# A change to a kernel

A Trainium2 kernel in raw Bass. Each change is traced through the code before it is run; then its result is given, and at the end why.

## The inputs

From the reference program:

~~~python
D_MODEL = 2048
BATCH = 1
SEQ = 128
DEPTH = 1
DEC_BATCH = 1
DEC_SEQ = 256
PAST_LEN = 128
GRID_W = 64
HEAD_DIM = 128
Q_BLOCK = 128
EPS = 1e-6
ROPE_THETA = 10000.0
DA_HEADS = 4
DA_DH = HEAD_DIM // 2
LRU_WIDTH = 512
LRU_BLOCKS = 4
LRU_BS = LRU_WIDTH // LRU_BLOCKS
LRU_C = 8.0
CONV_W = 4
CONV_LEFT = 2
NA_HEADS = 4
NA_ROWS = 8
NA_COLS = 16
GQA_Q_HEADS = 4
GQA_KV_HEADS = 2
IN_SPLITS = (DA_HEADS * HEAD_DIM, DA_HEADS * HEAD_DIM, DA_HEADS * HEAD_DIM,
             LRU_WIDTH, LRU_WIDTH,
             NA_HEADS * HEAD_DIM, NA_HEADS * HEAD_DIM, NA_HEADS * HEAD_DIM,
             GQA_Q_HEADS * HEAD_DIM, GQA_KV_HEADS * HEAD_DIM, GQA_KV_HEADS * HEAD_DIM)
IN_WIDTH = sum(IN_SPLITS)
MIX_WIDTH = DA_HEADS * HEAD_DIM + LRU_WIDTH + NA_HEADS * HEAD_DIM + GQA_Q_HEADS * HEAD_DIM
FFN_HIDDEN = ((8 * D_MODEL // 3 + 255) // 256) * 256
kernel_name = "hybrid_diffusion_parallel_heads_step"
~~~

The reference program's inputs, by name, type and shape:

~~~text
x_prompt: float32 [1, 128, 2048]
x_sample: float32 [1, 256, 2048]
cache_diff_kv: float32 [1, 1, 2, 128, 4, 128]
state_rglru: float32 [1, 1, 2, 512]
cache_na_kv: float32 [1, 1, 2, 128, 4, 128]
cache_gqa_kv: float32 [1, 1, 2, 128, 2, 128]
c: float32 [1, 2048]
c_ctx: float32 [2048]
w_mod: float32 [1, 2048, 12288]
b_mod: float32 [1, 12288]
norm_g: float32 [1, 4, 2048]
w_in: float32 [1, 2048, 5120]
diff_lambda_w: float32 [1, 4, 64]
lru_conv_w: float32 [1, 4, 512]
lru_conv_b: float32 [1, 512]
lru_gate_w: float32 [1, 2, 2, 4, 128, 128]
lru_gate_b: float32 [1, 2, 2, 512]
lru_lambda: float32 [1, 2, 512]
na_rpb: float32 [1, 4, 15, 31]
gqa_qk_g: float32 [1, 2, 128]
w_out: float32 [1, 2048, 2048]
w_ffn_in: float32 [1, 2048, 11264]
w_ffn_out: float32 [1, 5632, 2048]
~~~

## The kernel

This version passes the check below. Parts that the changes do not touch are left out, as marked.

~~~python
from contextlib import ExitStack
import numpy as np
import concourse.bass as bass
from concourse import mybir
F32 = mybir.dt.float32
F32R = mybir.dt.float32r
ALU = mybir.AluOpType
ACT = mybir.ActivationFunctionType
AX_X = mybir.AxisListType.X
P = 128
D = 2048
CTX, LAT = 128, 256
TB = (CTX + LAT) // P
T = CTX + LAT
KD = D // P
NC = 512
KG = 4
HD = 128
IN_W = 5120
IN_N = IN_W // NC
FFN = 5632
FFN_N = FFN // NC
FK = FFN // P
MOD_N = 6 * D // NC
EPS = 1e-6
LAM_INIT = 0.8 - 0.6 * 1.0
# ... lines 27 to 30 left out
RING = 2
HK = KG // 2
KH = KD // 2
KG2 = FK // KG
EARLY = 4
IN_STEPS = IN_N * KG
OUT_N = D // NC
OUT_KG = [1, 3, 0, 2]
STEPS = IN_STEPS + OUT_N * KG
# ... lines 40 to 64 left out
PLAN = tile_plan()
N_TILES = len(PLAN)
TILE = {key: t for t, key in enumerate(PLAN)}
# ... lines 68 to 73 left out
SH_M, SC_M, G_M, SH_F, SC_F, G_F = (KD * j for j in range(6))
# ... lines 75 to 90 left out
        for tb in range(TB):
# ... lines 92 to 122 left out
def build(nc, wst, xt_d, x_p, x_s, cdiff, state, cna, cgqa, c, c_ctx, b_mod, norm_g, lam_w, conv_w,
# ... lines 124 to 130 left out
    H0 = HI0 + RING * KG * NC * 4
    U0 = H0 + 2 * KD * T * 4
    P0 = U0 + FK * T * 4
    def at(name, shape, off, dt=F32):
        return nc.alloc_sbuf_tensor_at(name, shape, dt, offset=base + off)
    x_sb = at("x_sb", [P, TB, D], X0)
# ... lines 137 to 153 left out
    nabias = at("nabias", [P, 4, 2, 4, GRID_W], U0 + 12288)
    kvC = at("kvC", [P, 2, 512], U0 + 20480)
    rows_st = at("rows_st", [8, P], X0 + 15872)
    raw = at("raw", [P, RAW, KG, NC], RW0)
    whi = at("whi", [P, 2 * RING, HK * NC], HI0, F32R)
    wlo = at("wlo", [P, 2 * RAW, HK * NC], RW0, F32R)
    h_hi = at("h_hi", [P, KD, T], H0, F32R)
    h_lo = at("h_lo", [P, KD, T], H0 + KD * T * 4, F32R)
    j_hi = [at(f"j_hi{s}", [P, KG, T], H0 + s * 12288, F32R) for s in range(2)]
# ... lines 163 to 173 stand in the diff
    rows2 = at("rows2", [P, P], U0 + 57856)
    silu = at("silu", [P, 2, 2, KD], U0 + 58368)
    U = at("U", [P, IN_N, TB, NC], U0)
    pool_t = at("pool_t", [P, 768], U0 + 61440)
    gw = at("gw", [P, 4, P], U0 + 64512)
    y1 = [at(f"y1_{n}", [P, TB, NC], off) for n, off in enumerate((U0, U0 + 61440, U0 + 6144, U0 + 36864))]
    y1p = y1[0:3] + [at("y1p_3", [P, TB, NC], X0 + 16384)]
    h3T = at("h3T", [P, FK, T], U0)
    ident = at("ident", [P, P], P0)
# ... lines 183 to 187 left out
    modrow = at("modrow", [P, NC], P0 + 3072)
    diag = at("diag", [P, KG, P], P0 + 3072)
    smalls = at("smalls", [P, 184], P0 + 5120)
    sm_at = [0]
    def small(name, n):
# ... lines 193 to 199 stand in the diff
    neglam, lamt = small("neglam", 1), small("lamt", 4)
    ssA, rsA = small("ssA", 12), small("rsA", 12)
    nds, negh = small("nds", 18), small("negh", 18)
    mxt, negm, psm, prc, cfa = small("mxt", 4), small("negm", 4), small("psm", 8), small("prc", 8), small("cfa", 1)
    spt = small("spt", 32)
    NG, CW, CB, GB, LL, ST = 0, 64, 80, 84, 100, 108
    with ExitStack() as ctx:
        ps = [ctx.enter_context(nc.psum_tensor(f"ps{b}", [P, NC], F32)) for b in range(8)]
        sem = lambda name: ctx.enter_context(nc.semaphore(name))
        raw_in = [sem(f"raw_in{s}") for s in range(RAW)]
        w_hi, w_lo, w_used, m_used = sem("w_hi"), sem("w_lo"), sem("w_used"), sem("m_used")
        par_in, par2_in, x_in, tab_in = sem("par_in"), sem("par2_in"), sem("x_in"), sem("tab_in")
        xp_zero = sem("xp_zero")
        sp_a, sp_e = sem("sp_a"), sem("sp_e")
        par_t, par_cp = sem("par_t"), sem("par_cp")
        silu_t, stat_ok = sem("silu_t"), sem("stat_ok")
        sq_done, rs_done, xn_done = sem("sq_done"), sem("rs_done"), sem("xn_done")
        sq_sum, ms_ps, ms_ok, dg3_ok, rb_ps = sem("sq_sum"), sem("ms_ps"), sem("ms_ok"), sem("dg3_ok"), sem("rb_ps")
        xt_ps = sem("xt_ps")
        h_f, h_hs, h_ls = sem("h_f"), sem("h_hs"), sem("h_ls")
        stat_z, mod_row, mod_tr = sem("stat_z"), sem("mod_row"), sem("mod_tr")
        mod_col, acc_ps, part_a, part_d, u_done, y_done = (sem(n) for n in ("mod_col", "acc_ps", "part_a", "part_d", "u_done", "y_done"))
        l_setup, gw_in = sem("l_setup"), sem("gw_in")
        l_tr, l_xp, l_xc = sem("l_tr"), sem("l_xp"), sem("l_xc")
        l_gate, l_tanh, l_q, l_a, l_tq = sem("l_gate"), sem("l_tanh"), sem("l_q"), sem("l_a"), sem("l_tq")
        l_s, l_mu = sem("l_s"), sem("l_mu")
        l_g1, l_g2, l_gg, l_y = sem("l_g1"), sem("l_g2"), sem("l_gg"), sem("l_y")
        dch, pch = sem("dch"), sem("pch")
        rpb_w, bias_in, bias_ok, nd_sq = sem("rpb_w"), sem("bias_in"), sem("bias_ok"), sem("nd_sq")
        kvd_in, kva_in, kvc_in = sem("kvd_in"), sem("kva_in"), sem("kvc_in")
        lam_p, lam_e, lam_ok = sem("lam_p"), sem("lam_e"), sem("lam_ok")
        rope_ok, mb_hi, mb_lo = sem("rope_ok"), sem("mb_hi"), sem("mb_lo")
        st_t, st_cp = sem("st_t"), sem("st_cp")
        sc_ps, mx, ex, pr = sem("sc_ps"), sem("mx"), sem("ex"), sem("pr")
        t_ps, t_cp, pv_ps, o_ev = sem("t_ps"), sem("t_cp"), sem("pv_ps"), sem("o_ev")
# ... lines 235 to 241 stand in the diff
        stored = sem("stored")
        block = ctx.enter_context(nc.Block())
        def u1(tb, col, w):
            return U[:, col // NC, tb, col % NC:col % NC + w]
        def u3(col, w):
            return U[:, col // NC, :, col % NC:col % NC + w]
# ... lines 248 to 271 left out
        def used(*key):
            return 2 * GEMM_NO[TILE[key]] + 2
# ... lines 274 to 287 left out
        def _(sp):
            sp.dma_start(rows1[0:16, :], c.rearrange("a (k p) -> (a k) p", p=P)).then_inc(par_in, 16)
            sp.dma_start(rows1[16:32, :], c_ctx.rearrange("(k p) -> k p", p=P)).then_inc(par_in, 16)
            sp.dma_start(rows1[32:128, :], b_mod.rearrange("a (k p) -> (a k) p", p=P)).then_inc(par_in, 16)
            sp.dma_start(ident[:, :], ident_d).then_inc(par_in, 16)
            for t in range(N_TILES):
                if t >= RAW:
                    if t - RAW in GEMM_NO:
                        sp.wait_ge(w_used, 2 * GEMM_NO[t - RAW] + 2)
                    else:
                        sp.wait_ge(m_used, MOD_NO[t - RAW] + 1)
                if PLAN[t] in GATES_AT:
                    i = GATES_AT[PLAN[t]]
                    if i:
# ... lines 302 to 307 stand in the diff
                t = TILE[key]
                g = GEMM_NO[t]
                act.wait_ge(raw_in[t % RAW], 16 * (t // RAW + 1))
                for b in range(2):
                    if g >= RING:
                        act.wait_ge(w_used, 2 * (g - RING) + b + 1)
                    nc.scalar.activation(whi[:, 2 * (g % RING) + b], raw[:, t % RAW, HK * b:HK * b + HK].rearrange("p k n -> p (k n)"),
                                         ACT.Copy).then_inc(w_hi, 1)
            def rows_out(m):
# ... lines 317 to 319 left out
                nc.scalar.activation(modrow[:, :], ps[mod_bank(m)][:, :], ACT.Copy).then_inc(mod_row, 1)
            def acc_ready(s, tb):
                if tb < TB - 1:
                    act.wait_ge(acc_ps, 2 * ENDS[s] + tb + 1)
                else:
                    act.wait_ge(w_used, used(*step_key(s)))
            def part_out(s):
                for tb in range(TB):
                    acc_ready(s, tb)
                    nc.scalar.activation(U[:, s, tb, :], ps[in_bank(s, tb)][:, :], ACT.Copy).then_inc(part_a, 1)
            def u_out(n, tbs):
                for tb in tbs:
                    acc_ready(last_step(n), tb)
                    nc.scalar.activation(U[:, n, tb, :], ps[in_bank(last_step(n), tb)][:, :], ACT.Copy).then_inc(u_done, 1)
# ... lines 334 to 344 left out
            nc.scalar.activation(pc1[:, :], ps[4][:, 0:128], ACT.Copy).then_inc(par_cp, 1)
            act.wait_ge(par_cp, 1)
            nc.scalar.activation(silu[:, 0].rearrange("p j k -> p (j k)"), pc1[:, 0:32], ACT.Tanh,
                                 scale=0.5).then_inc(silu_t, 1)
            act.wait_ge(par_t, 2)
            nc.scalar.activation(pc2[:, 0:116], ps[5][:, 0:116], ACT.Copy).then_inc(par_cp, 1)
            act.wait_ge(sp_a, 1)
            nc.scalar.activation(spt[:, 8:16], spt[:, 0:8], ACT.Exp, scale=-1.0).then_inc(sp_e, 1)
            act.wait_ge(x_in, 16)
            for q in range(4):
                nc.scalar.activation(sq[:, KG * q:KG * q + KG, :], xT[:, KG * q:KG * q + KG, :], ACT.Square).then_inc(sq_done, 1)
            def h_high(ks, done, src):
                for k in ks:
                    act.wait_ge(h_f, done + k + 1)
                    nc.scalar.activation(h_hi[:, k, :], src[:, k, :], ACT.Copy).then_inc(h_hs, 1)
# ... lines 360 to 376 left out
            def lru_gates(i):
                for g in range(4):
                    d, kind = g % 2, g // 2
                    act.wait_ge(l_gate, i * 4 + g + 1)
                    nc.scalar.activation((RT, II)[kind][d][:, 0:LW], ps[4 + g][:, 0:LW], ACT.Tanh,
                                         bias=hb[:, i + 8 * d + 4 * kind:i + 8 * d + 4 * kind + 1],
                                         scale=0.5).then_inc(l_tanh, 1)
# ... lines 384 to 392 left out
            def norm_squares(heads, col, sl0, done):
                for a in range(TB * heads):
                    if done + a >= 6:
                        act.wait_ge(nd_sq, done + a - 5)
                    nc.scalar.activation(pool_t[:, P * ((done + a) % 6):P * ((done + a) % 6) + P], u1(a // heads, col + a % heads * HD, HD),
                                         ACT.Square, accum_out=nds[:, sl0 + a:sl0 + a + 1]).then_inc(nd_sq, 1)
            def t_out(task):
# ... lines 400 to 416 left out
                nc.scalar.activation(dst, ps[6][:, 0:w], ACT.Copy).then_inc(t_cp, 1)
            def exponent(u):
# ... lines 419 to 424 left out
                for j in range(nsoft(kind)):
                    ins = nc.scalar.activation(probs(u, j)[:, 0:w],
                                               probs(u, j)[:, 0:w] if local else ps[score_bank(u, j)][:, 0:w], ACT.Exp,
                                               bias=negm[:, 2 * (u % 2) + j:2 * (u % 2) + j + 1],
                                               scale=1.0 if local else (0.125 if kind == "A" else HD ** -0.5),
                                               accum_out=psm[:, 2 * (u % 4) + j:2 * (u % 4) + j + 1])
                ins.then_inc(ex, 1)
            def group_out(s, tb):
# ... lines 433 to 438 left out
                elif s < IN_STEPS + OUT_N:
# ... lines 440 to 446 left out
                    nc.scalar.activation(y1p[n][:, tb, :], ps[tb][:, :], ACT.Copy).then_inc(y_part, 1)
                elif s >= STEPS - OUT_N:
                    n = s % OUT_N
                    act.wait_ge(y_add, TB * (s - IN_STEPS - OUT_N) + tb + 1)
                    if n == 0 and tb == 0:
# ... lines 452 to 458 stand in the diff
                    if task[0] in ("P", "K", "Q"):
                        t_out(task)
                if s < STEPS - OUT_N:
                    group_out(s, tb)
                for what, u in GAPS[g]:
                    if what == "S":
                        exponent(u)
                for what, u in GAPS[g]:
                    if what == "V" and UNITS[u][0] == "A":
                        a = u - A0
                        act.wait_ge(o_ev, u + 1)
                        if a >= 3:
                            act.wait_ge(ss_ok, a - 2)
                        nc.scalar.activation(junk[a % 3][:, :], q_of(u), ACT.Square, accum_out=ssA[:, a:a + 1]).then_inc(ss_ok, 1)
                if g == TB * IN_STEPS - 1:
                    act.wait_ge(st_t, 1)
                    nc.scalar.activation(rows_st[0:8, :], ps[3][0:8, 0:P], ACT.Copy).then_inc(st_cp, 1)
                if g in CONV:
                    kind, h = CONV[g]
                    act.wait_ge(cv_ps, CONV_NO[kind, h] + 1)
                    nc.scalar.activation(h_hi[:, KBASE[kind] + h, :], ps[3][:, 0:T], ACT.Copy).then_inc(cv_hi, 1)
                if s >= STEPS - OUT_N:
                    group_out(s, tb)
            for s in range(STEPS):
# ... lines 483 to 502 left out
                if s == EARLY * KG:
                    act.wait_ge(lam_p, 1)
                    nc.scalar.activation(lamt[:, 2:4], lamt[:, 0:2], ACT.Exp).then_inc(lam_e, 1)
# ... lines 506 to 509 left out
                if s in (IN_STEPS - 2, IN_STEPS - 1):
                    act.wait_ge(w_used, used("in", IN_N - 1, 1))
                    for n in range(2 * (s % 2), 2 * (s % 2) + 2):
                        nc.scalar.activation(h_hi[:, 4 + n, :].rearrange("p (t f) -> p t f", f=P),
                                             u3(BX + n * P, P), ACT.Copy).then_inc(mb_hi, 1)
                if s >= EARLY * KG:
                    gap(s, 0)
                    gap(s, 1)
            def y_out(y, n, last):
                act.wait_ge(w_used, last)
# ... lines 520 to 533 stand in the diff
                if f + 1 < FK:
                    hi("up", f + 1, 0)
                act.wait_ge(w_used, used("up", f, 0))
                nc.scalar.activation(h3T[:, f, :], ps[2 * (f % 4)][:, 0:T], ACT.Tanh, scale=0.5).then_inc(s_tanh, 1)
                if f + 1 < FK:
                    hi("up", f + 1, 1)
            for n in range(4):
                for q in range(KG2):
                    hi("down", n, q)
                    v = n * KG2 + q
                    if n == 0:
                        act.wait_ge(h3_ok, KG * q + KG)
                    if v < 2:
                        act.wait_ge(w_used, used("up", FK - 1, 1))
                    else:
                        act.wait_ge(w_used, used("down", (v - 2) // KG2, (v - 2) % KG2))
# ... lines 550 to 556 stand in the diff
                g = GEMM_NO[t]
                for b in range(2):
                    pe.wait_ge(w_lo, 2 * g + b + 1)
                    yield b, whi[:, 2 * (g % RING) + b], wlo[:, 2 * (t % RAW) + b]
            def mod_tile(m, kg):
                t = TILE[("mod", m, kg)]
                if kg == 0 and m >= 2:
                    pe.wait_ge(mod_col, m if m >= 8 else m - 1)
                pe.wait_ge(raw_in[t % RAW], 16 * (t // RAW + 1))
                for kk in range(KG):
                    k = KG * kg + kk
                    ins = nc.tensor.matmul(ps[mod_bank(m)][32 * kk:32 * kk + 32, :], stat[:, 2 * k:2 * k + 32], raw[:, t % RAW, kk, :],
                                           start=(kg == 0), stop=(kg == KG - 1), tile_position=(0, 32 * kk),
                                           skip_group_check=True)
# ... lines 571 to 576 left out
            def rows_tile(key, kg, bank, xh, xl, k_last):
                for b, wh, wl in halves(TILE[key]):
                    for kk in range(HK):
                        k = KG * kg + HK * b + kk
                        cols = slice(kk * NC, (kk + 1) * NC)
                        for tb in range(TB):
                            xs = slice(tb * P, (tb + 1) * P)
                            acc = ps[bank + tb][:, :]
                            nc.tensor.matmul(acc, xh[:, kk + HK * b, xs], wh[:, cols], start=(k == 0), stop=False)
                            nc.tensor.matmul(acc, xl[:, kk + HK * b, xs], wh[:, cols], start=False, stop=False)
# ... lines 587 to 592 stand in the diff
                    if e < 0:
                        return
                    if e < EARLY:
                        pe.wait_ge(part_a, TB * e + tb + 1)
                    else:
# ... lines 598 to 605 left out
                else:
                    pe.wait_ge(y_add, TB * (s - IN_STEPS - OUT_N - 1) + tb + 1)
# ... lines 608 to 614 left out
            def step_tile(s, mid, gap):
                kg = step_key(s)[2]
                parts = list(halves(TILE[step_key(s)]))
                alone = s < EARLY * KG or s >= IN_STEPS
                first, last = alone or kg == 0, alone or kg == KG - 1
                for tb in range(TB):
                    bank_freed(s, tb)
                    xs = slice(tb * P, (tb + 1) * P)
                    acc = ps[in_bank(s, tb)][:, :]
                    for b, wh, wl in parts:
                        for kk in range(HK):
                            k = KG * kg + HK * b + kk
                            cols = slice(kk * NC, (kk + 1) * NC)
# ... lines 628 to 633 left out
                        if tb == TB - 1:
                            ins.then_inc(w_used, 1)
                        elif tb == 0 and b == 0 and mid is not None and s < EARLY * KG:
                            mod_turn(mid)
                    if last and tb < TB - 1:
                        ins.then_inc(acc_ps, 1)
                    if tb == 0 and mid is not None and s >= EARLY * KG:
                        mod_turn(mid)
# ... lines 642 to 651 stand in the diff
            nc.tensor.transpose(ps[5][:, 0:116], rows2[0:116, :], ident[0:116, 0:116]).then_inc(par_t, 1)
            pe.wait_ge(stat_ok, 1)
            pe.wait_ge(stat_z, 1)
            for kg in range(KG):
                mod_tile(0, kg)
            pe.wait_ge(sq_sum, 1)
            nc.tensor.matmul(ps[0][:, 0:T], ones[:, :], sq[:, 0, :], start=True, stop=True).then_inc(ms_ps, 1)
# ... lines 659 to 666 left out
            pe.wait_ge(xn_done, 4)
# ... lines 668 to 716 left out
            def scores(u):
# ... lines 718 to 724 left out
                for j in range(nsoft(kind)):
                    part = slice(64 * j, 64 * j + 64) if kind == "A" else slice(0, P)
# ... lines 727 to 766 left out
            def gains(idx):
# ... lines 768 to 772 left out
                elif idx < 8:
                    pe.wait_ge(y_g, 3 * (n - 1))
                else:
                    pe.wait_ge(y_g, 3 * n)
                nc.tensor.matmul(ps[gain_bank(idx)][:, :], ones[:, :], diag[:, :, :].rearrange("p f n -> p (f n)"),
                                 start=True, stop=True).then_inc(g_ps, 1)
            def gap(g):
                for what, n in GAPS[g]:
                    if what == "V":
                        values(n)
                    elif what == "P":
                        p_transposes(n)
                    elif what == "K":
                        keys_turn(n)
                    elif what == "Q":
                        queries_turn(n)
                    else:
                        scores(n)
                if g == TB * IN_STEPS - 1:
                    pe.wait_ge(l_y, 4)
                    pe.wait_ge(mod_col, 22)
                    nc.tensor.transpose(ps[3][0:8, 0:P], stc[:, :], ident[:, :]).then_inc(st_t, 1)
                if g in CONV:
                    turn_back(*CONV[g])
                if g >= TB * (STEPS - OUT_N) and g % TB < 2:
                    gains(2 * (g // TB - STEPS + OUT_N) + g % TB)
            for s in range(STEPS):
# ... lines 800 to 802 left out
                for kg in kgs:
                    mod_tile(m, kg)
                step_tile(s, m if KG - 1 in kgs else None, gap)
                i, phase = (s - EARLY * KG + 1) // 3, (s - EARLY * KG + 1) % 3
                if 0 <= i < 4 and phase == 0:
                    lru_turn(i)
# ... lines 809 to 815 stand in the diff
            def up(k, bank, w, xs, first, last):
                return nc.tensor.matmul(ps[bank][:, 0:T], w[:, k % KH * P:(k % KH + 1) * P], xs[:, k, :], start=first, stop=last)
            def up_k(k, bank, wh, wl):
                up(k, bank, wh, h_hi, k == 0, False)
                up(k, bank, wh, h_lo, False, False)
                return up(k, bank, wl, h_hi, False, k == KD - 1)
            first = [list(halves(TILE[("up", 0, part)])) for part in range(2)]
            for k in range(KD):
                pe.wait_ge(h_ls, KD + k + 1)
                for part in range(2):
                    b, wh, wl = first[part][k // KH]
                    ins = up_k(k, part, wh, wl)
                    if part == 0 and k % KH == KH - 1:
                        ins.then_inc(w_used, 1)
                if k + 5 < KD:
                    x_transpose(k + 5)
            ins.then_inc(w_used, 2)
            for f in range(1, FK):
                for part in range(2):
                    if f >= 4 and part == 0:
                        pe.wait_ge(h3_ok, f - 3)
                    for b, wh, wl in halves(TILE[("up", f, part)]):
                        for k in range(KH * b, KH * b + KH):
                            ins = up_k(k, 2 * (f % 4) + part, wh, wl)
                        ins.then_inc(w_used, 1)
            for n in range(4):
                if n >= 2:
                    pe.wait_ge(y_done, n - 1)
                for q in range(KG2):
                    v = n * KG2 + q
# ... lines 846 to 851 stand in the diff
        @block.vector
        def _(dve):
            count = [0]
            def link(ins):
                count[0] += 1
                ins.then_inc(dch, 1)
                dve.wait_ge(dch, count[0])
            V = nc.vector
            def lo(*key):
                t = TILE[key]
                g = GEMM_NO[t]
                for b in range(2):
                    dve.wait_ge(w_hi, 2 * g + b + 1)
                    V.tensor_tensor(wlo[:, 2 * (t % RAW) + b], raw[:, t % RAW, HK * b:HK * b + HK].rearrange("p k n -> p (k n)"),
                                    whi[:, 2 * (g % RING) + b].bitcast(F32), ALU.subtract).then_inc(w_lo, 1)
# ... lines 867 to 887 left out
            dve.wait_ge(sq_done, 2)
            link(V.tensor_tensor(sq[:, 0:4, :], sq[:, 0:4, :], sq[:, 4:8, :], ALU.add))
            dve.wait_ge(sq_done, 3)
            link(V.tensor_tensor(sq[:, 0:4, :], sq[:, 0:4, :], sq[:, 8:12, :], ALU.add))
            dve.wait_ge(sq_done, 4)
# ... lines 893 to 898 left out
            V.tensor_reduce(xss[:, :], dsel[:, :, :], AX_X, ALU.add).then_inc(ms_ok, 1)
            dve.wait_ge(rs_done, 1)
# ... lines 901 to 949 left out
            def part_add(s):
                n, kg = in_step(s)
# ... lines 952 to 971 left out
            def lru_decay(i):
                for d in range(2):
                    dve.wait_ge(l_tanh, i * 4 + d + 1)
                    sp = sp4[:, 4 * d + i:4 * d + i + 1]
# ... lines 976 to 1004 left out
            def row_max(u):
# ... lines 1006 to 1008 left out
                scale = 0.125 if kind == "A" else HD ** -0.5
                for j in range(nsoft(kind)):
# ... lines 1011 to 1013 left out
                    if kind == "C" and tb > 0:
                        dve.wait_ge(t_ps, probs_free(u))
                        dve.wait_ge(bias_ok, 1)
                        src, scale = probs(u, 0)[:, 0:w], 1.0
# ... lines 1018 to 1042 left out
            def group_add(s, tb):
# ... lines 1044 to 1048 left out
                else:
                    dve.wait_ge(w_used, used(*step_key(s)))
                if j == 1:
                    dve.wait_ge(y_part, TB * n + tb + 1)
                else:
                    dve.wait_ge(y_add, TB * (s - IN_STEPS - 2 * OUT_N) + tb + 1)
# ... lines 1055 to 1059 left out
            def gap(s, tb):
                g = TB * s + tb
                for what, u in GAPS[g]:
                    if what == "V":
                        evict(u)
                for what, u in GAPS[g]:
                    if what == "S":
                        row_max(u)
                group_add(s, tb)
                for what, u in GAPS.get(g - 1, []):
                    if what == "S":
                        weights_of(u)
                if g in A_SCALE:
                    h = A_SCALE[g]
                    dve.wait_ge(ra_ok, 1)
                    for a in range(TB * h, TB * h + TB):
                        o = q_of(A0 + a)
                        V.tensor_scalar(o, o, rsA[:, a:a + 1], 1.0 - LAM_INIT, ALU.mult, ALU.mult).then_inc(oa_sc, 1)
                if g in CONV:
                    kind, h = CONV[g]
                    dve.wait_ge(cv_hi, CONV_NO[kind, h] + 1)
                    k = KBASE[kind] + h
                    V.tensor_tensor(h_lo[:, k, :], ps[3][:, 0:T], h_hi[:, k, :].bitcast(F32), ALU.subtract).then_inc(cv_lo, 1)
            def diagonal(g0, n, cond, idx):
                if idx:
                    dve.wait_ge(g_ps, idx)
                for f in range(4):
                    ins = V.tensor_scalar(diag[:, f, :], ident[:, :], modc[:, g0 + 4 * n + f, cond:cond + 1], None, ALU.mult)
                ins.then_inc(dg_ok, 1)
            def y_gate(y, n, idx):
                dve.wait_ge(g_ps, idx + 2)
                for tb in range(TB):
                    dve.wait_ge(y_cp, 3 * n + tb + 1)
                    V.tensor_tensor(y[:, tb, n * NC:(n + 1) * NC], y[:, tb, n * NC:(n + 1) * NC],
                                    ps[7 if tb == 0 else 6][:, :], ALU.mult).then_inc(y_g, 1)
            def y1_gate(n, tb):
                dve.wait_ge(g_ps, 2 * n + (1 if tb == 0 else 2))
                dve.wait_ge(y_sq, TB * n + tb + 1)
                V.tensor_tensor(y1[n][:, tb, :], y1[n][:, tb, :], ps[4 + 2 * (n % 2) + (tb > 0)][:, :], ALU.mult).then_inc(y_g, 1)
            lo("in", *in_step(0))
            for s in range(STEPS):
                i, phase = (s - EARLY * KG) // 3, (s - EARLY * KG) % 3
                lru = 0 <= i < 4
                m, kgs = mod_tiles(s)
# ... lines 1104 to 1111 stand in the diff
                        y1_gate(n - 1, tb)
                if lru and phase == 0:
                    lru_conv(i)
                if KG - 1 in kgs and s < EARLY * KG:
                    mod_out(m)
# ... lines 1117 to 1130 left out
                if s in (IN_STEPS - 2, IN_STEPS - 1):
                    for b in range(2 * (s % 2), 2 * (s % 2) + 2):
                        dve.wait_ge(mb_hi, b + 1)
                        V.tensor_tensor(h_lo[:, 4 + b, :].rearrange("p (t f) -> p t f", f=P), u3(BX + b * P, P),
                                        h_hi[:, 4 + b, :].rearrange("p (t f) -> p t f", f=P).bitcast(F32),
                                        ALU.subtract).then_inc(mb_lo, 1)
                if s == IN_STEPS + 7:
                    dve.wait_ge(mod_col, 24)
                    gain(G_M, 1, False)
                    gain(SC_F, 2, True)
# ... lines 1141 to 1162 stand in the diff
                if f + 1 < FK:
                    lo("up", f + 1, 0)
                dve.wait_ge(s_tanh, f + 1)
                V.scalar_tensor_tensor(h3T[:, f, :], h3T[:, f, :], 1.0, ps[2 * (f % 4)][:, 0:T], ALU.add, ALU.mult).then_inc(s_silu, 1)
                if f + 1 < FK:
                    lo("up", f + 1, 1)
                dve.wait_ge(w_used, used("up", f, 1))
                dve.wait_ge(s_silu, f + 1)
                V.scalar_tensor_tensor(h3T[:, f, :], h3T[:, f, :], 0.5, ps[2 * (f % 4) + 1][:, 0:T], ALU.mult, ALU.mult).then_inc(h3_ok, 1)
            for n in range(4):
                for q in range(KG2):
                    v = n * KG2 + q
                    lo("down", n, q)
                    dve.wait_ge(jh, v + 1)
                    V.tensor_tensor(j_lo[v % 2][:, :, :], h3T[:, KG * q:KG * q + KG, :], j_hi[v % 2][:, :, :].bitcast(F32),
                                    ALU.subtract).then_inc(jl, 1)
                    if q == 1 and n:
# ... lines 1180 to 1191 stand in the diff
            count = [0]
            def link(ins):
                count[0] += 1
                ins.then_inc(pch, 1)
                pool.wait_ge(pch, count[0])
            G.memset(ones[:, :], 1.0)
            link(G.memset(negh[:, :], -0.5))
            def inv_rms(out, sums, n, width_):
                link(G.tensor_scalar(out, sums, 1.0 / width_, EPS, ALU.mult, ALU.add))
                return G.tensor_tensor(out, out, negh[:, 0:n], ALU.pow)
            G.memset(stat[:, 2 * KD:], 0.0).then_inc(stat_z, 1)
# ... lines 1203 to 1209 left out
            inv_rms(xrs[:, :], xss[:, :], 3, D).then_inc(rs_done, 1)
            pool.wait_ge(h_ls, KD)
            G.memset(XP[:, :], 0.0).then_inc(xp_zero, 1)
# ... lines 1213 to 1218 left out
            def halves(v, left):
                n = v.shape[-1]
                while n > left:
                    n //= 2
                    link(G.tensor_tensor(v[:, :, 0:n], v[:, :, 0:n], v[:, :, n:2 * n], ALU.add))
# ... lines 1224 to 1228 left out
            G.tensor_tensor(lamt[:, 0:2], lp[:, :, 0], lp[:, :, 1], ALU.add).then_inc(lam_p, 1)
            def norm_d(heads, col, gi, sl0, done):
                pool.wait_ge(nd_sq, done)
# ... lines 1232 to 1257 left out
            def store(dst, src):
                pool.dma_start(dst, src).then_inc(stored, 16)
                stores[0] += 16
            for n in range(4):
                pool.wait_ge(l_xp, n + 1)
                link(G.tensor_tensor(GT[:, 0:T], BGT[:, 0:T], BGT[:, 0:T], ALU.mult))
                link(G.tensor_scalar(GT[:, 0:T], GT[:, 0:T], 0.044715, 1.0, ALU.mult, ALU.add))
                G.tensor_tensor(GT[:, 0:T], GT[:, 0:T], BGT[:, 0:T], ALU.mult).then_inc(l_g1, 1)
                pool.wait_ge(l_g2, n + 1)
                link(G.tensor_scalar(GG[:, 0:T], GG[:, 0:T], 1.0, 0.5, ALU.add, ALU.mult))
# ... lines 1268 to 1273 stand in the diff
                    rope(DQ, 4, 32, 192, 320)
                    rope(DK, 2, 32, 192, 320)
                    pool.sem_inc(rope_ok, 1)
            store(o_gqa[0, 0, 0].rearrange("s h d -> s (h d)"), u1(0, DK, 256))
            store(o_gqa[0, 0, 1].rearrange("s h d -> s (h d)"), u1(0, DV, 256))
            pool.wait_ge(l_y, 4)
            pool.dma_start(kvA[:, :, :], cdiff.rearrange("b a j p h d -> p (b a j) (h d)")).then_inc(kva_in, 16)
            pool.wait_ge(u_done, TB * 2)
            rope(AQ, 8, 16, 64, 128)
            rope(AK, 8, 16, 64, 128)
            pool.sem_inc(rope_ok, 1)
# ... lines 1285 to 1293 stand in the diff
            pool.wait_ge(rpb_w, 80)
            pool.dma_start(kvC[:, :, :], cna.rearrange("b a j p h d -> p (b a j) (h d)")).then_inc(kvc_in, 16)
            for h in range(4):
                for r in range(4):
# ... lines 1298 to 1302 left out
            G.tensor_tensor(nb, nb, tables[:, 0:64].unsqueeze(1).to_broadcast([P, 32, GRID_W]), ALU.add).then_inc(bias_ok, 1)
            pool.wait_ge(u_done, TB * (IN_N - EARLY))
            store(o_na[0, 0, 0].rearrange("s h d -> s (h d)"), u1(0, CK, 512))
            store(o_na[0, 0, 1].rearrange("s h d -> s (h d)"), u1(0, CV, 512))
            pool.wait_ge(st_cp, 1)
            store(o_state.rearrange("b a d (k p) -> (b a d k) p", p=P), rows_st[0:8, :])
            pool.wait_ge(ss_ok, 12)
            link(inv_rms(rsA[:, :], ssA[:, :], 12, HD))
            pool.sem_inc(ra_ok, 1)
            pool.wait_ge(pv_ps, NU)
            pool.wait_ge(y_add, 2 * TB * OUT_N)
# ... lines 1314 to 1342 stand in the diff
        "gqa_qk_g"]
_OUTS = [(1, CTX, D), (1, LAT, D), (1, 1, 2, CTX, 4, HD), (1, 1, 2, 512), (1, 1, 2, CTX, 4, HD), (1, 1, 2, CTX, 2, HD)]
def weight_tiles(w_mod, w_in, w_out, w_ffn_in, w_ffn_out):
    def rows(w, n, kg):
        block = w[KG * P * kg:KG * P * (kg + 1), NC * n:NC * (n + 1)]
        return block.reshape(KG, P, NC).transpose(1, 0, 2).reshape(P, KG * NC)
# ... lines 1349 to 1363 left out
def shape_tables():
# ... lines 1365 to 1368 left out
    parts = [np.concatenate([mask, mask])]
# ... lines 1370 to 1395 left out
~~~

## The check

Each version is built for the chip and then run in the instruction-level simulator with its race detector on. The run must end, and the outputs must be finite and agree with the reference within bounds. A version can fail by a data race, a semaphore race, a deadlock, NaN or inf, wrong values, a read of memory that it has not written, or a refusal by the build. The simulator fills memory that was never written with NaN and refuses most reads of bytes that still belong to an earlier tile.

## Change 1, to the kernel above

~~~diff
--- before.py
+++ after.py
@@ -163,11 +163,12 @@
     j_lo = [at(f"j_lo{s}", [P, KG, T], H0 + s * 12288 + 6144, F32R) for s in range(2)]
     y2 = at("y2", [P, TB, D], H0 + KD * T * 4)
     ppad = at("ppad", [GRID_W, 4 * NA_RHO, PADW], H0 + 34816)
-    xn = at("xn", [P, 2, D], U0 + 43008)
     sq = at("sq", [P, KD, T], U0)
     xnT = at("xnT", [P, KD, T], U0 + 12288)
     ysq = at("ysq", [P, 4 * TB, NC], U0 + 12288)
-    dump = at("dump", [P, D], H0)
+    dump = at("dump", [P, 2 * TB, D // 2], H0)
+    ysd = at("ysd", [P, TB, NC], U0)
+    gate_sb = at("gate_sb", [P, 2, NC], U0 + 8192)
     dg3 = at("dg3", [P, TB, P], U0 + 2 * TB * D * 4)
     dsel = at("dsel", [P, TB, P], U0 + 2 * TB * D * 4 + 1536)
     rows1 = at("rows1", [P, P], U0 + 57344)
@@ -193,7 +194,7 @@
         sm_at[0] += n
         assert sm_at[0] <= 184
         return smalls[:, sm_at[0] - n:sm_at[0]]
-    xss, xrs = small("xss", 3), small("xrs", 3)
+    xss, xrs, xsh = small("xss", 3), small("xrs", 3), small("xsh", 6)
     yss, yrs = small("yss", 12), small("yrs", 3)
     hb, sp4 = small("hb", 16), small("sp4", 8)
     stc = small("stc", 8)
@@ -235,7 +236,8 @@
         rc_ok, ss_ok, ra_ok, oa_sc = sem("rc_ok"), sem("ss_ok"), sem("ra_ok"), sem("oa_sc")
         cv_ps, cv_hi, cv_lo = sem("cv_ps"), sem("cv_hi"), sem("cv_lo")
         dg_ok, g_ps, y_part, y_add, y_cp, y_g = (sem(n) for n in ("dg_ok", "g_ps", "y_part", "y_add", "y_cp", "y_g"))
-        y_sq, y_rs, x1_ok, x1_in = sem("y_sq"), sem("y_rs"), sem("x1_ok"), sem("x1_in")
+        y_sq, o_ps, x1_ok, x1_in = sem("y_sq"), sem("o_ps"), sem("x1_ok"), sem("x1_in")
+        out_st, gate_ok = sem("out_st"), sem("gate_ok")
         s_tanh, s_silu, h3_ok = sem("s_tanh"), sem("s_silu"), sem("h3_ok")
         jh, jl = sem("jh"), sem("jl")
         fin = sem("fin")
@@ -302,6 +304,12 @@
                         sp.wait_ge(l_gate, 4 * i)
                     sp.dma_start(gw[:, :, :], gate_w.rearrange("a d g n c e -> (a n) c (d g) e")[i]).then_inc(gw_in, 16)
                 sp.dma_start(raw[:, t % RAW].rearrange("p k n -> p (k n)"), wst[t]).then_inc(raw_in[t % RAW], 16)
+            for tb in range(TB):
+                for b in range(2):
+                    part = slice(D // 2 * b, D // 2 * (b + 1))
+                    sp.wait_ge(fin, 2 * tb + b + 1)
+                    sp.dma_start(y_p[0, :, part] if tb == 0 else y_s[0, (tb - 1) * P:tb * P, part], x_sb[:, tb, part]).then_inc(out_st, 16)
+            sp.wait_ge(out_st, 2 * TB * 16)
         @block.scalar
         def _(act):
             def hi(*key):
@@ -452,7 +460,7 @@
                         act.wait_ge(stored, 7 * 16)
                         act.wait_ge(cv_lo, 12)
                     nc.scalar.activation(ysq[:, TB * n + tb, :], y1[n][:, tb, :], ACT.Square,
-                                         accum_out=yss[:, 4 * tb + n:4 * tb + n + 1]).then_inc(y_sq, 1)
+                                         scale=D ** -0.5, accum_out=yss[:, 4 * tb + n:4 * tb + n + 1]).then_inc(y_sq, 1)
             def gap(s, tb):
                 g = TB * s + tb
                 for task in GAPS[g]:
@@ -520,14 +528,15 @@
                 for tb in range(TB):
                     b = ps[3 * (n % 2) + tb]
                     nc.scalar.activation(y[:, tb, n * NC:(n + 1) * NC], b[:, :], ACT.Copy).then_inc(y_cp, 1)
-                    ins = nc.scalar.activation(b[:, :], b[:, :], ACT.Square, accum_out=yss[:, 4 * tb + n:4 * tb + n + 1])
+                    ins = nc.scalar.activation(b[:, :], b[:, :], ACT.Square, scale=D ** -0.5,
+                                               accum_out=yss[:, 4 * tb + n:4 * tb + n + 1])
                 ins.then_inc(y_done, 1)
             gap(STEPS - 1, 2)
             for tb in range(TB):
-                act.wait_ge(x1_ok, tb + 1)
-                if tb:
-                    act.wait_ge(sq_done, 4 + tb)
-                nc.scalar.activation(dump[:, :], x_sb[:, tb, :], ACT.Square, accum_out=xss[:, tb:tb + 1]).then_inc(sq_done, 1)
+                for b in range(2):
+                    act.wait_ge(x1_ok, 2 * tb + b + 1)
+                    nc.scalar.activation(dump[:, 2 * tb + b, :], x_sb[:, tb, D // 2 * b:D // 2 * (b + 1)], ACT.Square,
+                                         scale=D ** -0.5, accum_out=xsh[:, 2 * tb + b:2 * tb + b + 1]).then_inc(sq_done, 1)
             hi("up", 0, 1)
             h_high(range(KD), KD, xnT)
             for f in range(FK):
@@ -550,7 +559,14 @@
                     nc.scalar.activation(j_hi[v % 2][:, :, :], h3T[:, KG * q:KG * q + KG, :], ACT.Copy).then_inc(jh, 1)
                     if q == 1 and n:
                         y_out(y2, n - 1, used("down", n - 1, KG2 - 1))
-            y_out(y2, 3, used("down", 3, KG2 - 1))
+            act.wait_ge(w_used, used("down", 3, 1))
+            act.wait_ge(g_ps, 16)
+            for j in range(2):
+                nc.scalar.activation(gate_sb[:, j, :], ps[7 - j][:, :], ACT.Copy).then_inc(gate_ok, 1)
+            for tb in range(TB):
+                act.wait_ge(o_ps, tb + 1)
+                nc.scalar.activation(ysd[:, tb, :], ps[3 + tb][:, :], ACT.Square, scale=D ** -0.5,
+                                     accum_out=yss[:, 4 * tb + 3:4 * tb + 4]).then_inc(y_sq, 1)
         @block.tensor
         def _(pe):
             def halves(t):
@@ -587,6 +603,19 @@
                             ins = nc.tensor.matmul(acc, xh[:, kk + HK * b, xs], wl[:, cols],
                                                    start=False, stop=(k == k_last))
                     ins.then_inc(w_used, 1)
+            def last_tile(key, kg, bank, xh, xl, k_last):
+                parts = list(halves(TILE[key]))
+                for tb in range(TB):
+                    xs = slice(tb * P, (tb + 1) * P)
+                    acc = ps[bank + tb][:, :]
+                    for b, wh, wl in parts:
+                        for kk in range(HK):
+                            k = KG * kg + HK * b + kk
+                            cols = slice(kk * NC, (kk + 1) * NC)
+                            nc.tensor.matmul(acc, xh[:, kk + HK * b, xs], wh[:, cols], start=False, stop=False)
+                            nc.tensor.matmul(acc, xl[:, kk + HK * b, xs], wh[:, cols], start=False, stop=False)
+                            ins = nc.tensor.matmul(acc, xh[:, kk + HK * b, xs], wl[:, cols], start=False, stop=(k == k_last))
+                    ins.then_inc(o_ps, 1)
             def bank_freed(s, tb):
                 if s < EARLY * KG:
                     e = s - 2
@@ -642,10 +671,10 @@
                     gap(TB * s + tb)
             def x_transpose(k):
                 b = ps[xt_bank(k)]
-                for tb in range(TB - 1):
-                    nc.tensor.transpose(b[:, tb * P:(tb + 1) * P], xn[:, tb, k * P:(k + 1) * P], ident[:, :])
-                nc.tensor.matmul(b[:, 2 * P:T], x_sb[:, 2, k * P:(k + 1) * P], diag[:, 0, :], start=True, stop=True,
-                                 skip_group_check=True).then_inc(xt_ps, 1)
+                for tb in range(TB):
+                    ins = nc.tensor.matmul(b[:, tb * P:(tb + 1) * P], x_sb[:, tb, k * P:(k + 1) * P], diag[:, tb, :],
+                                           start=True, stop=True, skip_group_check=True)
+                ins.then_inc(xt_ps, 1)
             pe.wait_ge(par_in, 64)
             nc.tensor.transpose(ps[4][:, 0:128], rows1[:, :], ident[:, :]).then_inc(par_t, 1)
             pe.wait_ge(par2_in, 96)
@@ -809,7 +838,7 @@
                 if 0 <= i < 4 and phase == 1:
                     lru_gates(i)
             pe.wait_ge(y_g, 12)
-            pe.wait_ge(x1_ok, TB)
+            pe.wait_ge(x1_ok, 2 * TB)
             pe.wait_ge(xn_done, 4 + TB)
             for k in range(5):
                 x_transpose(k)
@@ -846,6 +875,9 @@
                     pe.wait_ge(jl, v + 1)
                     if v == 0:
                         pe.wait_ge(h3_ok, FK)
+                    if v == 4 * KG2 - 1:
+                        last_tile(("down", n, q), q, 3 * (n % 2), j_hi[v % 2], j_lo[v % 2], FK - 1)
+                        break
                     rows_tile(("down", n, q), q, 3 * (n % 2), j_hi[v % 2], j_lo[v % 2], FK - 1)
                     if q in (4, 8):
                         gains(8 + 2 * n + q // 4 - 1)
@@ -1104,8 +1136,6 @@
                 n = s - (STEPS - OUT_N)
                 if s > EARLY * KG:
                     gap(s - 1, 2)
-                if n >= 0:
-                    diagonal(G_M, n, 1, 2 * n)
                 lo(*step_key(s + 1))
                 if n > 0:
                     for tb in range(TB):
@@ -1141,22 +1171,30 @@
                     gain(G_F, 3, False)
                 if s >= EARLY * KG:
                     gap(s, 1)
-            gap(STEPS - 1, 2)
+                if -1 <= n < OUT_N - 1:
+                    diagonal(G_M, n + 1, 1, 2 * n + 2)
             dve.wait_ge(x1_in, 32)
-            for tb in range(TB):
+            def residual(tb):
                 y1_gate(3, tb)
                 dve.wait_ge(y_g, 9 + tb + 1)
                 dve.wait_ge(rs_done, 2 + tb)
                 for n in range(4):
                     x = x_sb[:, tb, n * NC:n * NC + NC]
                     ins = V.scalar_tensor_tensor(x, y1[n][:, tb, :], yrs[:, tb:tb + 1], x, ALU.mult, ALU.add)
-                ins.then_inc(x1_ok, 1)
-            for tb in range(TB - 1):
-                dve.wait_ge(x1_ok, tb + 1)
+                    if n % 2:
+                        ins.then_inc(x1_ok, 1)
+            def norm_diagonal(tb):
                 dve.wait_ge(rs_done, 5 + tb)
-                V.tensor_scalar(xn[:, tb, :], x_sb[:, tb, :], xrs[:, tb:tb + 1], None, ALU.mult).then_inc(xn_done, 1)
-            dve.wait_ge(rs_done, 7)
-            V.tensor_scalar(diag[:, 0, :], ident[:, :], xrs[:, 2:3], None, ALU.mult).then_inc(xn_done, 1)
+                if tb == 0:
+                    dve.wait_ge(g_ps, 8)
+                V.tensor_scalar(diag[:, tb, :], ident[:, :], xrs[:, tb:tb + 1], None, ALU.mult).then_inc(xn_done, 1)
+            residual(0)
+            gap(STEPS - 1, 2)
+            residual(1)
+            norm_diagonal(0)
+            residual(2)
+            norm_diagonal(1)
+            norm_diagonal(2)
             lo("up", 0, 1)
             mod_and_split(range(KD), KD, SC_F, SH_F)
             for f in range(FK):
@@ -1180,12 +1218,17 @@
                         y_gate(y2, n - 1, 8 + 2 * (n - 1))
                     if q in (3, 6):
                         diagonal(G_F, n, 1 if q == 3 else 0, 8 + 2 * n + (q == 6))
-            y_gate(y2, 3, 14)
-            dve.wait_ge(y_g, 24)
-            dve.wait_ge(rs_done, 8)
+            dve.wait_ge(gate_ok, 2)
+            dve.wait_ge(y_g, 21)
             for tb in range(TB):
-                V.scalar_tensor_tensor(x_sb[:, tb, :], y2[:, tb, :], yrs[:, tb:tb + 1], x_sb[:, tb, :],
-                                       ALU.mult, ALU.add).then_inc(fin, 1)
+                dve.wait_ge(o_ps, tb + 1)
+                V.tensor_tensor(y2[:, tb, 3 * NC:], ps[3 + tb][:, :], gate_sb[:, 0 if tb == 0 else 1, :], ALU.mult).then_inc(y_g, 1)
+                dve.wait_ge(y_g, 21 + tb + 1)
+                dve.wait_ge(rs_done, 8 + tb)
+                for b in range(2):
+                    c = slice(D // 2 * b, D // 2 * (b + 1))
+                    V.scalar_tensor_tensor(x_sb[:, tb, c], y2[:, tb, c], yrs[:, tb:tb + 1], x_sb[:, tb, c],
+                                           ALU.mult, ALU.add).then_inc(fin, 1)
         @block.gpsimd
         def _(pool):
             G = nc.gpsimd
@@ -1268,6 +1311,9 @@
                 G.tensor_tensor(GG[:, 0:T], GG[:, 0:T], BGT[:, 0:T], ALU.mult).then_inc(l_gg, 1)
                 if n == 0:
                     norm_d(2, DK, 1, 12, 6)
+                    pool.wait_ge(lam_e, 1)
+                    link(G.tensor_tensor(lamt[:, 0:1], lamt[:, 3:4], lamt[:, 2:3], ALU.subtract))
+                    G.tensor_scalar(neglam[:, :], lamt[:, 0:1], 1.0, -LAM_INIT, ALU.mult, ALU.add).then_inc(lam_ok, 1)
                 if n == 1:
                     norm_d(4, DQ, 0, 0, 18)
                 if n == 2:
@@ -1285,9 +1331,6 @@
             pool.wait_ge(u_done, TB * 3)
             store(o_diff[0, 0, 0].rearrange("s h d -> s (h d)"), u1(0, AK, 512))
             store(o_diff[0, 0, 1].rearrange("s h d -> s (h d)"), u1(0, AV, 512))
-            pool.wait_ge(lam_e, 1)
-            link(G.tensor_tensor(lamt[:, 0:1], lamt[:, 3:4], lamt[:, 2:3], ALU.subtract))
-            G.tensor_scalar(neglam[:, :], lamt[:, 0:1], 1.0, -LAM_INIT, ALU.mult, ALU.add).then_inc(lam_ok, 1)
             pool.wait_ge(pv_ps, A0)
             pool.wait_ge(l_xp, 4)
             pool.wait_ge(stored, stores[0])
@@ -1314,29 +1357,32 @@
             pool.wait_ge(stored, stores[0])
             pool.dma_start(x_sb[:, 0, :], x_p.rearrange("a s d -> (a s) d")).then_inc(x1_in, 16)
             pool.dma_start(x_sb[:, 1:3, :], x_s.rearrange("a (t p) d -> p (a t) d", p=P)).then_inc(x1_in, 16)
-            def y_sums(done):
-                pool.wait_ge(y_done, done)
+            def row_means(count, done):
                 ys = yss[:, :].rearrange("p (t n) -> p t n", n=4)
-                halves(ys, 2)
+                pool.wait_ge(count, done)
                 link(G.tensor_tensor(yrs[:, :], ys[:, :, 0], ys[:, :, 1], ALU.add))
-                inv_rms(yrs[:, :], yrs[:, :], 3, D).then_inc(rs_done, 1)
-            ys = yss[:, :].rearrange("p (t n) -> p t n", n=4)
-            pool.wait_ge(y_sq, 9)
-            link(G.tensor_tensor(yrs[:, :], ys[:, :, 0], ys[:, :, 1], ALU.add))
-            link(G.tensor_tensor(yrs[:, :], yrs[:, :], ys[:, :, 2], ALU.add))
+                link(G.tensor_tensor(yrs[:, :], yrs[:, :], ys[:, :, 2], ALU.add))
+                link(G.tensor_scalar(yrs[:, :], yrs[:, :], 1.0, EPS, ALU.mult, ALU.add))
+            def row_scale(tb):
+                r = yrs[:, tb:tb + 1]
+                link(G.tensor_tensor(r, r, yss[:, 4 * tb + 3:4 * tb + 4], ALU.add))
+                G.tensor_tensor(r, r, negh[:, 0:1], ALU.pow).then_inc(rs_done, 1)
+            row_means(y_sq, 9)
             for tb in range(TB):
                 pool.wait_ge(y_sq, 9 + tb + 1)
-                r = yrs[:, tb:tb + 1]
-                link(G.tensor_tensor(r, r, ys[:, tb, 3:4], ALU.add))
-                link(G.tensor_scalar(r, r, 1.0 / D, EPS, ALU.mult, ALU.add))
+                row_scale(tb)
+            for tb in range(TB):
+                r = xrs[:, tb:tb + 1]
+                pool.wait_ge(sq_done, 4 + 2 * tb + 1)
+                link(G.tensor_scalar(r, xsh[:, 2 * tb:2 * tb + 1], 1.0, EPS, ALU.mult, ALU.add))
+                pool.wait_ge(sq_done, 4 + 2 * tb + 2)
+                link(G.tensor_tensor(r, r, xsh[:, 2 * tb + 1:2 * tb + 2], ALU.add))
                 G.tensor_tensor(r, r, negh[:, 0:1], ALU.pow).then_inc(rs_done, 1)
+            pool.wait_ge(rs_done, 7)
+            row_means(y_done, 3)
             for tb in range(TB):
-                pool.wait_ge(sq_done, 4 + tb + 1)
-                inv_rms(xrs[:, tb:tb + 1], xss[:, tb:tb + 1], 1, D).then_inc(rs_done, 1)
-            y_sums(4)
-            for tb in range(TB):
-                pool.wait_ge(fin, tb + 1)
-                store(y_p[0] if tb == 0 else y_s[0, (tb - 1) * P:tb * P, :], x_sb[:, tb, :])
+                pool.wait_ge(y_sq, 12 + tb + 1)
+                row_scale(tb)
             pool.wait_ge(stored, stores[0])
 _INS = ["x_prompt", "x_sample", "cache_diff_kv", "state_rglru", "cache_na_kv", "cache_gqa_kv", "c", "c_ctx", "b_mod",
         "norm_g", "diff_lambda_w", "lru_conv_w", "lru_conv_b", "lru_gate_w", "lru_gate_b", "lru_lambda", "na_rpb",
~~~

### Trace

1. Hunks in order.
 - Allocations: `xn` goes; `dump` becomes [P, 6, 1024] at H0; new `ysd` [P,3,512] at U0 and `gate_sb` [P,2,512] at U0+8192; `xsh` takes 6 columns of `smalls`.
 - Semaphores: `y_rs` goes; `o_ps`, `out_st`, `gate_ok` arrive.
 - sync: six half-row output stores after the weight loop, each waiting on `fin`.
 - scalar: Square gets `scale=D ** -0.5`; x1 squares by halves into `xsh`; the last `y_out` gives way to gate copies and three squares into `ysd`.
 - tensor: `last_tile`; `x_transpose` uses three diagonals; `x1_ok` wait becomes 6; v=43 breaks out.
 - vector: `diagonal(G_M)` moved; residual and diagonals interleaved; the tail is per tb.
 - gpsimd: lambda moved; row sums rewritten; output stores removed.

2. Sizes. `dump` is 6*1024*4 = 24576 bytes from H0, inside `h_hi` (16*384*4 = 24576). `ysd` is 6144 bytes, U0 to U0+6144. `gate_sb` is 4096 bytes, U0+8192 to U0+12288. `smalls` grows by 6 columns. Its named consumers: xss3+xrs3+xsh6+yss12+yrs3+hb16+sp4 8+stc8 = 59; neglam1, lamt4 = 64; ssA, rsA 24 = 88; nds, negh 36 = 124; mxt4, negm4, psm8, prc8, cfa1 = 149; spt32 = 181. The limit is 184; nothing printed passes it.

3. Does `dump` overwrite h_hi while something reads it? The squares wait `x1_ok`, which follows `y1_gate(3, tb)` and `y_sq` 9+tb+1. For tb=0 this can happen while PE still works on the last group, tb=2 of step STEPS-1, which reads its left operand. OUT_KG is [1,3,0,2], so the last 4 steps use kg=2, k = 8..11. `h_hi[:, 8..11]` occupies H0+12288 to H0+18432. `dump[:, 0]` is H0..H0+4096, dump 1 to 8192, dump 2 to 12288, dump 3 to 16384. Slices 0 and 1 (tb=0) cover k 0..5, finished with kg 0 and 1. Slices 2 and 3 are tb=1. On the scalar queue, `gap(STEPS - 1, 2)` precedes all the squares, and its `group_out` waits for `y_add` of tb=2, which waits for `w_used` of the last step. So every step matmul has completed before any dump write. `y2` lies at H0+24576, clear of dump.

4. Vector order against scalar. Vector: last loop pass `gap(s,1)`, then wait x1_in, `residual(0)`, then `gap(STEPS-1,2)`. `residual(0)` waits `y_sq` 10 and `rs_done` 2. Scalar gives y_sq 10 in `group_out(STEPS-1,0)`, needing `y_add` for that tb, which vector's `gap(s,0)` added. Rs_done 2 comes from pool after y_sq 10. x1_in needs pool's `y_add` 2*TB*OUT_N = 24, reached after the second add pass; y_add totals 36, and 24 is reached before the adds of the last four steps. The pool store waits finish. `y1_gate(3,0)` waits g_ps 7. PE issues `gains` idx 6 in the gap of s=STEPS-1, tb=0, and idx 7 in tb=1. Gains 6 needs diagonal 6.

5. Diagonal move. The call is at the end of pass s: n=-1 builds n=0 idx 0; n=0 builds n=1 idx 2; n=2 builds n=3 idx 6. Does `diagonal(…,2n+2)` deadlock on `g_ps` = 2n+2? For n=0, it waits for gains 1, which PE issues at step STEPS-4, tb=1's gap. Gains idx 1 needs dg_ok presumably (left out) and maybe `y_g`. The printed `elif` line for idx<8 waits `y_g` 3*(n-1), with n = idx//2, which is ≤0 for n=0 and 1; the branch ahead of it is left out. For n=2: gains 4 needs y_g 3, produced by y1_gate(0,*), which vector runs in the pass n=1. Gains 4 is at step STEPS-2, and the diagonal that follows waits g_ps 4 at the end of pass n=1, after y1_gate(0). Gains 5 at pass n=2, y_g 3 done; diagonal n=3 waits g_ps 6. Gains 5 sits in PE gap of tb=1 of step STEPS-2, after step_tile tb 0,1, whose `bank_freed` wants y_add of the previous step, tb; vector gave tb 2 of the previous step at `gap(s-1,2)` at the head of pass s. Weights for step s are lo'd in pass s-1 and `up` 0 part 0 in the final one. No cycle.

6. Is ordering intact between diag build n and gains with condition 1 or 0? `diagonal(G_M, n, 1, ·)` is one of two per step; the cond-0 diagonal sits in the left-out or printed head. Idx 0 with `if idx` skips the wait: diag at P0+3072 of size 4*128*4 = 2048, sharing `modrow`, whose last use is mod row 23. `mod_col >= 24` at s == IN_STEPS+7 on vector precedes; n=-1 is s = STEPS-5 = IN_STEPS+11, later. First diagonal reads modc G_M, produced by `gain(G_M, 1, False)` at IN_STEPS+7 on the same engine, long before, though the wait is not printed.

7. `norm_diagonal(0)` writes diag[:,0] after `g_ps` 8; gains 7 is the last reader. The wait covers tb 1, 2. PE gives g_ps 8 in the gap of tb=1, step STEPS-1, needing dg_ok 8 from the cond-0 diagonal, which is issued before `gap(s,1)` or after it in left-out lines, all ahead of residual. `rs_done` 5+tb: pool yields 1 initially, 2,3,4 for row_scale, 5,6,7 for xrs. `norm_diagonal(0)` wants 5, from pool after sq_done 6, needing scalar squares of x1_ok 1,2, after `gap(STEPS-1,2)` on scalar, which needs vector's y_add; vector has issued `gap(STEPS-1,2)` before. Scalar: y_sq 12 in that gap needs y_add only. Fine. `residual(1)` waits rs_done 3, pool: y_sq 11. All ordered, no cycle.

8. x transposes. PE waits xn_done 4+3 = 7 and x1_ok 6. For each k, three matmuls, start=True on disjoint column ranges of one bank; each is a complete sum, and first_mm clears bits only, not data. x.T @ diag gives the scaled transpose. Operand dtypes both F32, as the tb=2 line had. `diag[:, tb, :]` written for all three. The bank from `xt_bank(k)` and its conflicts are as before.

9. Sq regions and xnT: `ysq` at U0+12288 .. and `xnT` at the same place: y_sq-written squares precede. Removing xn frees only. y1[1] at U0+61440, y1[3] U0+36864: `xnT` spans U0+12288..36864, clear of it.

10. Sums: scale D^-0.5 squared gives 1/D, so the sum is the mean; `*1.0 + EPS` then adding the last part is equal to mean + EPS. `row_means` uses ys slots 0,1,2 and EPS, then slot 3. For xsh: half 0 + EPS + half 1. Values right. Is scale applied on all writers of yss? The `y_out`, the y1 square and the tail square into `ysd` all carry it. The initial xss path uses inv_rms with D, untouched.

11. Second `row_means(y_done, 3)` overwrites yrs: residual readers finished by x1_ok, as sq_done 10 implies x1_ok 6, and pool waited on it. yss rewritten by y_out: pool's reads of the first pass ended at rs_done 4; y_out is far later, following h3 and transposes on xn_done. y_done increments once per y_out n=0,1,2, giving 3, and ACT is in FIFO with completions in order within one y_out; only the last ins increments. That pattern existed.

12. Tail. Scalar: `act.wait_ge(w_used, used("down", 3, 1))` then g_ps 16; it copies ps[7] and ps[6] into gate_sb. Gains idx for n: q=4 gives 8+2n, q=8 gives 9+2n; for n=3: 14, 15, so g_ps 15 then 16. `gain_bank`: y_gate used ps[7] for tb=0, ps[6] otherwise; gate_sb[:,0]=ps[7], index 0 for tb 0. Matches. Does g_ps 16 need something later on scalar? Gains(14) waits y_g 3n = 21 for idx>=8; with n = idx//2 = 7 that is 21 total: 12 from y1 plus 9 from y2 n=0..2. Vector y_gate(y2,2) at q=1 of n=3 provides 21. Dg_ok from q=3,6. Gains 14 at q=4, diagonal at q=3 and q=6; g_ps waits hold. The scalar reaches g_ps 16 after issuing every j_hi, so nothing starves.

13. Gate_sb and ysd over h3T. h3T spans U0..U0+22*... FK=44, 44*384*4 = 67584 bytes. ysd covers h3T f 0..3; gate_sb covers f 5.33..8, that is f=5,6,7. Last readers: n=3 down, q=0 and 1: j_hi (scalar itself, FIFO but needs completion) and vector j_lo `h3T[:, 4q:4q+4]`. Scalar waits w_used used("down",3,1), meaning PE finished q=1 (v=34), which required jl 35 and jh 35. That covers f 0..7 exactly. ysd f 0..3 likewise. Closed with a completed count, provided w_used is monotone; PE increments in order.

14. Does w_used lack the last two increments matter? last_tile replaces w_used by o_ps for v=43. Waiters: sp loop waits for t - RAW tiles, up to N_TILES-1-RAW; the last tile is not among them. Scalar `hi` waits earlier ones. `y_out(y2,3,…)` is gone. Pool waits none. No waiter is stranded.

15. last_tile banks: v=43, n=3, bank 3: ps[3..5]. start=False, following rows_tile q=0 with k==0. Each tb does parts b=0,1; `halves` yields w_lo waits up front. `list(halves)` is fine, the same as step_tile. o_ps increments per tb on the last matmul. Scalar reads ps[3+tb] with Square while vector reads ps[3+tb] with tensor_tensor: both wait o_ps tb+1 and nothing orders them. Scalar: `nc.scalar.activation(ysd[:, tb, :], ps[3 + tb][:, :], ...)`; vector: `V.tensor_tensor(y2[:, tb, 3 * NC:], ps[3 + tb][:, :], gate_sb…)`. The PSUM page of the Trainium skill says ScalarE-read with VectorE-read on one bank × quadrant raises PSUM_COLLISION, reads against reads included. The waits released are the same: vector's are `gate_ok` 2, `y_g` 21, `o_ps` tb+1, all satisfied before o_ps 1 in a normal run; scalar's is `o_ps` 1. Both start on ps[3] at once. For tb=1, vector passes rs_done 8, which needs y_sq 13, so scalar's ps[3] read is over, but scalar's ps[4] read needs only o_ps 2 and is unordered with vector's ps[4] read.

16. Can existing lines show the same pairing tolerated? In `h_lo` conv: vector reads ps[3] after cv_hi, i.e. after scalar. In `y_gate`, y_cp orders. In the `up` stage: scalar Tanh, then vector waits s_tanh. For `y1_gate`, banks differ from scalar's. `row_max` and `exponent` are chained by mx. The old code orders every scalar/vector pair on a bank, so the pairing is new here.

17. Remaining tail. fin counts 2*tb+b+1 total 6; sp waits match; out_st 96 matches 6*16. Both halves of y2 columns: c for b=0 reads n 0,1; y_g 21 covers. Vector waits y_g 22+tb for its own write. ysd read by nobody. yrs row_scale(tb) before rs_done 8+tb. Counts agree.

18. Lambda move: pool's `lam_e` wait now in n==0 after l_gg. lam_e comes on scalar at s == EARLY*KG after lam_p, which pool gives earlier. Pool at n==0 waited l_xp 1, which arises at about s=16; no cycle is apparent. `neglam` is produced earlier than before, harmlessly.

19. Ranking: deadlock counts close, addresses close, values close. The unordered scalar and vector reads of ps[3] at the tail are a bank conflict, met at the end whichever engine is first. The forecast is a race report from a PSUM bank conflict on ps[3..5], the doubt being whether the checker counts two reads.

Verdict before the run: it fails with a data race (chance of passing: 35 in 100).

### Result

The version failed with a data race.

~~~text
PsumBankConflict: PSUM bank conflict (core 0): Activation READ(ps3) and the earlier DVE READ(ps3) both use PSUM bank 3, partitions 0-31, and nothing orders them: the earlier instruction is DVE instruction #1209 and engine Activation is only synchronized with DVE instructions through #1208.
Prior Instruction I-15152 : DVE TensorTensor wait:S[o_ps]>=1 out=[dt.float32@y2_91_set+1536:[[6144, 128], [1, 512]]] in=[dt.float32@ps3_set:[[512, 128], [1, 512]], dt.float32@gate_sb_98_set:[[1024, 128], [1, 512]]] op=AluOpType.mult  update:S[y_g]++1
Current Instruction I-2644 : ACT Activation wait:S[o_ps]>=1 out=[dt.float32@ysd_97_set:[[1536, 128], [1, 512]], dt.float32@smalls_121_set+15:[[184, 128], [1, 1]]] in=[dt.float32@ps3_set:[[512, 128], [1, 512]], 0, 0.02209708691207961, 0] func=ActivationFunctionType.Square  update:S[y_sq]++1
~~~

## Trying a fix

Step 15 found it: DVE #1209 and the Activation Square both wait only `o_ps` >= 1 and read `ps3`. The repair must order both reads for every `tb`; a vector wait on `y_sq` suits, since `rs_done` already holds vector's next use for that square.

~~~diff
--- before.py
+++ after.py
@@ -1223,4 +1223,5 @@
             for tb in range(TB):
                 dve.wait_ge(o_ps, tb + 1)
+                dve.wait_ge(y_sq, 12 + tb + 1)
                 V.tensor_tensor(y2[:, tb, 3 * NC:], ps[3 + tb][:, :], gate_sb[:, 0 if tb == 0 else 1, :], ALU.mult).then_inc(y_g, 1)
                 dve.wait_ge(y_g, 21 + tb + 1)
~~~

The 12 y1 squares leave `y_sq` at 12, so 13 + `tb` is the completed Square on `ps[3 + tb]`, and the product on that bank follows it. Scalar's tail waits for no vector product, so no cycle arises; later increments come from the same scalar queue. The following square uses another bank. What remains is a fault in the last stores or row sums hidden by this stop, which looks unlikely. Chance of passing: 90 in 100.

The patched version passed the check.

The run confirms that the wait on `y_sq` 12 + `tb` + 1 cures the fault in the simulator; the patched version was not run on a chip. It gives up only the overlap of square and product on one bank, which was the fault. The kept `o_ps` wait is redundant, as the square already waited for that count.

## Why change 1 failed

The rule is on the Trainium skill's PSUM page: ScalarE and VectorE must not access one bank and quadrant at once, reads against reads included. Colliding readers were measured there to get mostly wrong data along with the error.

Before the change, `y_out(y2, 3, ...)` copied and squared the banks on scalar, and `y_gate` multiplied the SBUF copy by `ps[7]` or `ps[6]`; vector did not read the product's banks there.

The trace in hindsight. The forecast was right, by the right cause; step 15 decided it. Its further pair on `ps[4]` at tb = 1 is the same slip in the code, with both sides on `o_ps` 2, though the run stopped at bank 3. The patched version orders that pair through `y_sq` 14.

Step 16 is false in "In `y_gate`, y_cp orders" as an instance of this pairing: `y_gate` reads `ps[7]` or `ps[6]`, while `y_out` reads banks 0 to 5, so `y_cp` orders the SBUF `y`. Its "The old code orders every scalar/vector pair on a bank" rested partly on left-out lines; that the kernel before the change passed the same check supports it. Step 5 also has one order reversed: the diagonal that waits `g_ps` 4 at the end of pass n=1 is the one that gains 4 reads, so it precedes gains 4 and does not follow it; the conclusion of no cycle stands.

The doubt whether the checker counts two reads is settled: it does. The pass of the patched version supports the counts of steps 4 to 14 in the simulator. Steps 6, 7 and 18 leaned partly on left-out lines.

To carry over. When a change makes ScalarE and VectorE both access one PSUM bank and quadrant, be it only to read, check that one engine's access is ordered after the completion of the other's; a shared wait on the matmul orders neither reader against the other.
